# A change to a kernel

A Trainium2 kernel in raw Bass. Each change is traced through the code before it is run; then its result is given, and at the end why.

## The inputs

From the reference program:

~~~python
D_MODEL = 1024
BATCH = 1
SEQ = 256
DEPTH = 2
N_CONV_LAYERS = DEPTH // 2
N_ATTN_LAYERS = DEPTH - N_CONV_LAYERS
N_HEADS = 8
HEAD_DIM = D_MODEL // (2 * N_HEADS)
V_HEAD_DIM = 2 * HEAD_DIM
CONV_WIDTH = 31
FFN_CONV_WIDTH = 3
D_FF = ((8 * D_MODEL // 3 + 255) // 256) * 256
N_BUCKETS = 32
MAX_DISTANCE = 128
MAX_EXACT = N_BUCKETS // 2
Q_BLOCK = 128
EPS = 1e-6
N_MIXERS = 2
CHUNK = 64
RMS_EPS = 1e-6
RWKV_HEAD = 64
RWKV_HEADS = D_MODEL // RWKV_HEAD
DECAY_LORA = max(32, int(round(1.8 * D_MODEL ** 0.5 / 32)) * 32)
A_LORA = max(32, int(round(1.8 * D_MODEL ** 0.5 / 32)) * 32)
GATE_LORA = max(32, int(round(0.6 * D_MODEL ** 0.8 / 32)) * 32)
GN_EPS = 64e-5
N_SHIFT_MIX = 6
SGU_BLOCK = 128
D_SGU = D_MODEL
SGU_GROUPS = 8
SGU_GROUP_DIM = D_SGU // SGU_GROUPS
LN_EPS = 1e-5
D_FF_2 = -(-8 * D_MODEL // (3 * 256)) * 256
N_A = (DEPTH + 1) // N_MIXERS + (0 if N_MIXERS == 2 else 0)
N_B = DEPTH // N_MIXERS
_drawn_inputs = setup_inputs
def setup_inputs(seed=0):
    out = dict(first_inputs(seed))
    for name, value in second_inputs(seed + 1).items():
        if name != "x":
            out[name + "_2"] = value
    return out
def setup_inputs(seed=0):
    import zlib
    import numpy as np
    out = dict(_drawn_inputs(seed))
    spreads = {}
    factors = {'cm_b1': 2.966, 'rwkv_gn_b_2': 3.584, 'sgu_b_in_2': 4.847, 'sgu_ln_b_2': 8.0}
    for name, (base, spread) in spreads.items():
        noise = np.random.default_rng([zlib.crc32(name.encode()), seed]).standard_normal(out[name].shape)
        drawn = base * np.exp(spread * noise) if base else spread * noise
        out[name] = __import__('jax').numpy.asarray(drawn.astype(out[name].dtype))
    for name, factor in factors.items():
        out[name] = (out[name] * factor).astype(out[name].dtype)
    return out
~~~

## The kernel

This version passes the check below. Parts that the changes do not touch are left out, as marked.

~~~python
from contextlib import ExitStack
import math
import numpy as np
import concourse.bass as bass
from concourse import mybir
F32 = mybir.dt.float32
F32R = mybir.dt.float32r
ALU = mybir.AluOpType
ACT = mybir.ActivationFunctionType
AX_X = mybir.AxisListType.X
ds = bass.ds
P = 128
D = 1024
T = 256
DC = D // P
DFF = 2816
FC = DFF // P
TAPS = 31
PE_TAPS = 16
PAD = TAPS - 1
HEADS = 8
# ... lines 22 to 28 left out
RN = 64
LORA = 64
# ... lines 31 to 38 stand in the diff
    ("att_v", 8, KT), ("att_k", 8, KT), ("att_q", 8, KT), ("att_out", 8, KT),
    ("ffn1_up", 2 * FC, KT), ("ffn1_down", 16, KT_DOWN),
    ("rw_r", 8, KT), ("rw_k", 8, KT), ("rw_v", 8, KT), ("rw_out", 8, KT),
# ... lines 42 to 46 left out
START, COUNT, TILES, OWN = {}, {}, {}, {}
_at, _own = 0, {KT: 0, KT_DOWN: 0}
for _n, _c, _k in PHASES:
    START[_n], COUNT[_n], TILES[_n], OWN[_n] = _at, _c, _k, _own[_k]
    _at += _c
    _own[_k] += _c
# ... lines 53 to 82 stand in the diff
    ("ffn_dw", 2 * 3 * 2 * FC), ("ffn_dwb", 2 * 2 * FC),
    ("norm_g2", 64), ("mix", 48), ("w0", 8), ("a0", 8), ("k_k", 8), ("k_a", 8), ("r_k", 8),
    ("gn_w", 8), ("gn_b", 8), ("sgu_b_in", 16), ("sgu_ln_w", 8), ("sgu_ln_b", 8),
]
COL = {}
_at = 0
for _n, _c in PARAMS:
    COL[_n] = _at
    _at += _c
NPAR = _at
# ... lines 93 to 95 left out
_at = 0
for _n, _c in CONSTS:
# ... lines 98 to 122 left out
def program(nc, w8, w11, wmod, par, con, xin, relb, crow, lora_in, lora_out, sgu_ws, sgu_bs, out):
    scratch = nc.dram_tensor("rel_bias_rows", (HEADS, 384), F32, kind="Internal").ap()
    with ExitStack() as ctx:
        used = {}
        def S(name):
            if name not in used:
                used[name] = ctx.enter_context(nc.semaphore(name))
            return used[name]
        base = nc.sbuf_base + (-nc.sbuf_base) % 32
        top = [base]
        def fixed(name, shape, dt=F32):
            n = 4 * int(np.prod(shape[1:]))
            t = nc.alloc_sbuf_tensor_at(name, shape, dt, offset=top[0])
            top[0] += n + (-n) % 32
            return t
# ... lines 138 to 143 left out
        X = fixed("X", [P, DC, T])
        par_sb = fixed("par_sb", [P, NPAR])
# ... lines 146 to 148 left out
        inv = fixed("inv", [P, 2, T])
# ... lines 150 to 152 left out
        rgain = fixed("rgain", [P, 4, DC])
        mod_sums = fixed("mod_sums", [P, 96])
        small = fixed("small", [P, 32])
# ... lines 156 to 161 stand in the diff
            return nc.alloc_sbuf_tensor_at(name, shape, dt, offset=arena + (int(place * F) + plus) // 32 * 32)
        Y = at(0, "Y", [P, DC, T])
        SQ = at(1, "SQ", [P, DC, T])
        HT = at(1, "HT", [P, DC, T])
        OH = at(2, "OH", [P, DC, T], F32R)
        OL = at(3, "OL", [P, DC, T], F32R)
# ... lines 168 to 181 left out
        bias = at(11, "bias", [P, HEADS, T])
# ... lines 183 to 233 left out
        STAT = PS[4]
        def col(name, n=0):
            return par_sb[:, COL[name] + n:COL[name] + n + 1]
        def cols(name, n, m):
            return par_sb[:, COL[name] + n:COL[name] + n + m]
# ... lines 239 to 241 left out
        ident, ones, heads_ones = const("ident"), const("ones"), const("heads")
# ... lines 243 to 245 left out
        mm_done, evac_done = S("mm_done"), S("evac_done")
        mod_done = S("mod_done")
# ... lines 248 to 262 left out
        def banks_free(eng, tb, b):
            n = 4 * tb + b
            if tb == 0 or b == 0:
                eng.wait_ge(S("yc_copied"), n)
                eng.wait_ge(S("state_made"), min(n, 4))
            elif b == 1:
                eng.wait_ge(S("t_added"), 48)
                eng.wait_ge(S("x_copied"), 48)
            else:
                eng.wait_ge(S("yc_copied"), n - 1)
        block = ctx.enter_context(nc.Block())
        def wait(eng, sem, value):
# ... lines 275 to 282 stand in the diff
            if b - a > 1:
                with eng.Fori(a, b) as i:
                    body(i, False)
            elif b - a == 1:
                body(a, a == n - 1)
            if b < n and b >= a:
                body(b, True)
# ... lines 290 to 301 stand in the diff
            def add(self, ins):
                ins.then_inc(self.sem, 1)
                self.n += 1
            def sync(self, but=0):
                self.eng.wait_ge(self.sem, self.n - but)
            def link(self, ins):
                self.add(ins)
                self.sync()
# ... lines 310 to 317 stand in the diff
                src = w8 if kt == KT else w11
                wait(sp, lo_made, START[name] - 3 + r + 4 * i)
                sp.dma_start(raw[:, r, 0:kt * P], src[ds(OWN[name] + 4 * i + r, 1)].rearrange("a p n -> p (a n)")
# ... lines 321 to 327 stand in the diff
                sp.wait_ge(S("rows_stored"), 16)
                sp.wait_ge(mod_done, 96)
                skewed = bass.AP(tensor=scratch.tensor, offset=0, ap=[[1, P], [384, HEADS], [1, T]])
                sp.dma_start(biasrev[:], skewed).then_inc(S("bias_landed"), 16)
            def lora_weights():
                sp.wait_ge(evac_done, START["rw_r"])
                sp.dma_start(l1[:], lora_in.rearrange("p (c n) -> p c n", c=DC)).then_inc(S("lora_landed"), 16)
                sp.dma_start(l2[:], lora_out.rearrange("p (c n) -> p c n", c=3)).then_inc(S("lora_landed"), 16)
            def gating_weights():
                sp.wait_ge(evac_done, START["sgu_v"])
                sp.dma_start(wsr[:], sgu_ws.rearrange("p (g j) -> p g j", g=DC)).then_inc(S("sgu_landed"), 16)
                sp.dma_start(bsb[:].rearrange("p g i -> p (g i)"), sgu_bs.to_broadcast([P, D])
                             ).then_inc(S("sgu_landed"), 16)
            after_four = {"att_q": distance_biases, "rw_r": lora_weights,
# ... lines 342 to 348 stand in the diff
                    sp.dma_start(par_sb[:], par).then_inc(par_landed, 16)
            for r in range(LEAD):
# ... lines 351 to 357 stand in the diff
                    elif isinstance(i, int) and i == 0:
                        before = NAMES[max(NAMES.index(name) - 1, 0)]
                        rides = before, COUNT[before] // SLOTS - 1, r + 1
                    else:
                        rides = name, i - 1, r + 1
                    if rides[0] != name or r == SLOTS - 1 or not isinstance(i, int) or i:
                        load_riders(*rides)
            for name in NAMES:
                if name == "conv_down":
                    sp.dma_start(con_sb[:, EARLY:NCONST], con[:, EARLY:NCONST]).then_inc(S("rest_landed"), 16)
                    sp.dma_start(small[0:32, 16:24], relb).then_inc(S("rest_landed"), 16)
                if name in after_four:
                    body(name, 0)
# ... lines 371 to 377 stand in the diff
            sp.wait_ge(S("stored"), 16 * DC)
        @block.tensor
        def _(pe):
            def early_taps(c, q):
                pe.wait_ge(S("diags_made"), c + 1)
                pe.wait_ge(evac_done, 2 * c + 2)
                wait(pe, S("cv_ready"), c - 1)
# ... lines 385 to 387 left out
                                    start=(j == 0), stop=(j == PE_TAPS - 1))
                ins.then_inc(S("taps_done"), 1)
# ... lines 390 to 396 stand in the diff
                    for r in range(SLOTS):
                        u = start + 4 * i + r
                        k0 = kt * (r % 2) if down else 0
                        bank = PS[r - r % 2 if down else r]
                        pe.wait_ge(lo_made, u + 1)
                        if not (fresh and isinstance(i, int) and i == 0):
                            wait(pe, evac_done, u - 3)
                        elif r == 0:
                            pe.wait_ge(evac_done, start)
                        for k in range(kt):
                            if r == 0 or (down and r == 1):
                                pe.wait_ge(S("hidden_split") if down else operand_ready, ready_at[name] + k0 + k + 1)
                            w = slice(k * P, (k + 1) * P)
                            first = k == 0 and (not down or r % 2 == 0)
                            final = k == kt - 1 and (not down or r % 2 == 1)
# ... lines 412 to 417 stand in the diff
                bodies(pe, name, body, peel_first=(start == 0) or peel_first)
            def sum_chunks(ready, base, src, columns, done):
                for c in range(DC):
                    pe.wait_ge(ready, base + c + 1)
                    ins = pe.matmul(STAT[:, columns:columns + T], ones, src[:, c], start=(c == 0), stop=(c == DC - 1))
                ins.then_inc(done, 1)
# ... lines 424 to 440 stand in the diff
            pe.wait_ge(con_landed, 16)
            norm(0)
# ... lines 443 to 523 left out
            for j, (c0, width, bank, p0) in enumerate([(0, LORA, 0, 0), (LORA, LORA, 1, LORA), (2 * LORA, P, 2, 0),
                                                       (2 * LORA + P, P, 3, 0)]):
                src = min(j, 2)
# ... lines 527 to 756 left out
        def _(act):
# ... lines 758 to 763 left out
            def layer(name, evacuate, peel_first=False):
                start, kt, nxt = START[name], TILES[name], next_tiles(name)
                def body(i, last):
                    for r in range(SLOTS):
                        if not (last and r >= LEAD):
                            weights_hi(name, i, r, kt)
                        elif nxt:
                            weights_hi(name, i, r, nxt)
                        evacuate(i, r, start + 4 * i + r)
                bodies(act, name, body, peel_first=peel_first or start == 0, peel_last=(nxt != kt or start == 0))
            def copy_out(dst, func=ACT.Copy, b=None):
                def evacuate(i, r, u):
# ... lines 776 to 780 left out
                    else:
                        ins = act.activation(o, PS[r][:, 0:T], func, bias=par_sb[:, ds(COL[b[0]] + b[1] + c, 1)])
# ... lines 783 to 790 stand in the diff
                    act.wait_ge(mm_done, u + 1)
# ... lines 792 to 821 stand in the diff
                    x_root(n)
                for dst, shift, base in shifts:
                    for c in range(DC):
# ... lines 825 to 829 left out
                        ins.then_inc(S("oh_ready"), 1)
            pair0 = {n: FC * k for k, n in enumerate(UP)}
            flatpar = par_sb
            def conv_ffn_up(name, l):
                def evacuate(i, r, u):
# ... lines 835 to 840 left out
                    act.activation(tmp[:, kind, q], PS[r][:, 0:T], ACT.Identity, scale=flatpar[:, ds(w, 1)],
                                   bias=flatpar[:, ds(b, 1)]).then_inc(S("tap2_made"), 1)
# ... lines 843 to 874 left out
            def conv_up(i, r, u):
                if r % 2:
                    act.wait_ge(mm_done, u + 1)
                    c = 2 * i + r // 2
                    wait(act, evac_done, START["conv_up"] + 4 * i + r - 3)
                    act.activation(tmp[:, 0, r // 2], PS[r][:, 0:T], ACT.Sigmoid,
                                   bias=par_sb[:, ds(COL["cm_b1"] + DC + c, 1)]).then_inc(S("glu_gate"), 1)
# ... lines 882 to 885 left out
            for c in range(DC):
                act.wait_ge(S("cv_centred"), c + 1)
                act.activation(SQ[:, c], cv[:, c], ACT.Square).then_inc(S("cvsq_ready"), 1)
            take_root(root[:, 0], PS[6][:, 0:T], 1 / D, eps, S("cv_var"), 1, S("cvroot_ready"))
            for c in range(DC):
                act.wait_ge(S("cv_scaled"), c + 1)
# ... lines 892 to 902 stand in the diff
                if 4 * i + r == 1:
                    late_root(2)
            layer("att_v", values_root, peel_first=True)
            def query_hi(c):
                act.wait_ge(S("ht_ready"), 2 * DC + c + 1)
                act.activation(PH[:, c], HT[:, c], ACT.Identity, bias=mods[:, 48 + c:49 + c]).then_inc(S("oh_ready"), 1)
# ... lines 909 to 913 left out
            act.wait_ge(evac_done, START["att_q"])
# ... lines 915 to 918 left out
            for n in range(NA + 2):
                if n < NA:
# ... lines 921 to 923 left out
                    for c in range(2):
                        act.activation(pr[:, s, c, 0:nk], ss[:, s, c, 0:nk], ACT.Exp, scale=-1.0,
                                       bias=small[:, 8 + 2 * s + c:9 + 2 * s + c],
                                       accum_out=small[:, 12 + 2 * s + c:13 + 2 * s + c]).then_inc(S("att_exp"), 1)
                if 1 <= n <= NA:
# ... lines 929 to 931 left out
                    wait(act, S("pv_done"), m - 1)
                    act.activation(aT[:, m % 2, 0:nk], PS[4 + m % 2][:, 0:nk], ACT.Copy).then_inc(S("aT_copied"), 1)
                if n >= 2:
# ... lines 935 to 938 left out
                    if m % 2:
                        act.wait_ge(S("o_copied"), m + 1)
                        act.activation(SQ[:, m // 2], O[:, m // 2], ACT.Square).then_inc(S("osq_ready"), 1)
            take_root(root[0:HEADS, 0], PS[0][0:HEADS, 0:T], 1 / P, eps[0:HEADS], S("ostat_done"), 1, S("oroot_ready"))
# ... lines 943 to 953 stand in the diff
                for c in range(DC):
                    act.wait_ge(S("xt_ready"), DC * n + c + 1)
                    act.activation(dst[:, c], xt[:, c % 4], ACT.Copy).then_inc(S("xh_ready"), 1)
# ... lines 957 to 963 left out
            act.activation(root[LORA:P, 0], PS[1][LORA:P, 0:T], ACT.Copy).then_inc(S("lora1_used"), 1)
# ... lines 965 to 967 left out
            act.activation(inv[:, 0], PS[3][:, 0:T], ACT.Sigmoid).then_inc(S("lora1_used"), 1)
            for j in range(3 * DC):
                b, c = divmod(j, DC)
                act.wait_ge(S("lora2_done"), j + 1)
                src = PS[4 + j % 4][:, 0:T]
# ... lines 973 to 1052 left out
            for g in range(4):
                act.wait_ge(S("gn_centred"), g + 1)
                act.activation(GQ[:, 2 * g:2 * g + 2], Yc[:, 2 * g:2 * g + 2], ACT.Square).then_inc(S("gnsq_ready"), 1)
            take_root(root[0:RH, 0], PS[4][0:RH, 0:T], 1 / RN, gn_eps[0:RH], S("gnvar_done"), 1, S("gnroot_ready"))
# ... lines 1057 to 1067 stand in the diff
                act.wait_ge(S("gelu_input"), first + k + 1)
                act.activation(dst[:, k], tmp[:, k % 4, 0], ACT.Gelu, bias=col("sgu_b_in", (DC if dst is Vs_ else 0) + k)
                               ).then_inc(evac_done, 1)
# ... lines 1071 to 1078 left out
            def gate_norm(i, r, u):
                k = 4 * i + r
                gelu_out(Us_, DC, k)
                if k in (1, 2):
                    for c in range(4 * (k - 1), 4 * (k - 1) + 4):
                        act.wait_ge(S("sv_centred"), c + 1)
                        act.activation(SQ[:, c], Vs_[:, c], ACT.Square).then_inc(S("svsq_ready"), 1)
                if k == 4:
                    take_root(root[:, 0], PS[6][:, 0:T], 1 / D, ln_eps, S("sv_var"), 1, S("svroot_ready"))
                if k in (5, 6):
                    for c in range(4 * (k - 5), 4 * (k - 5) + 4):
                        act.wait_ge(S("v_scaled"), c + 1)
                        act.activation(Vs_[:, c], Vs_[:, c], ACT.Identity, bias=col("sgu_ln_b", c)).then_inc(S("vn_ready"), 1)
            layer("sgu_u", gate_norm, peel_first=True)
            for g in range(4):
                act.wait_ge(S("vnt_done"), g + 1)
                act.activation(VNT[:, g // 2, 4 * (g % 2):4 * (g % 2) + 4].rearrange("p g c -> p (g c)"),
                               PS[4 + g][:, :], ACT.Copy).then_inc(S("vnt_copied"), 1)
# ... lines 1097 to 1107 stand in the diff
            chain = Chain(dve, S("dve_chain"))
            stt = dve.scalar_tensor_tensor
# ... lines 1110 to 1115 left out
            def mod_unit(m, s, landed):
                dve.wait_ge(mod_landed[s], 16 * landed)
                stt(out=modraw[:, s], in0=modraw[:, s], scalar=1.0, in1=cond[:], op0=ALU.mult, op1=ALU.mult,
                    accum_out=mod_sums[:, ds(m, 1)]).then_inc(mod_done, 1)
            def layer(name, evacuate=None, peel_all=False, peel_first=False):
                start, kt, nxt = START[name], TILES[name], next_tiles(name)
                def body(i, last):
                    for r in range(SLOTS):
                        if not (last and r >= LEAD):
                            weights_lo(name, i, r, kt)
                        elif nxt:
                            weights_lo(name, i, r, nxt)
                        if evacuate:
                            evacuate(i, r, start + 4 * i + r)
                        for m, s, landed in riders(name, i, r):
                            mod_unit(m, s, landed)
                if peel_all:
                    for i in range(COUNT[name] // SLOTS):
                        body(i, i == COUNT[name] // SLOTS - 1)
                else:
                    bodies(dve, name, body, peel_first=peel_first, peel_last=(nxt != kt))
# ... lines 1137 to 1155 stand in the diff
                dve.wait_ge(S("oh_ready"), oh_count[0])
                stt(out=OL[:, c], in0=X[:, c], scalar=gain(c), in1=OH[:, c].bitcast(F32), op0=ALU.mult, op1=ALU.subtract
                    ).then_inc(operand_ready, 1)
            def late_inverse(n):
                invert(inv[:, 1], root[:, 1], S("xroot_ready"), n + 1)
            def low_part(src, h, l, c, shift=None):
                oh_count[0] += 1
                dve.wait_ge(S("oh_ready"), oh_count[0])
# ... lines 1164 to 1179 left out
            def par_gain(name, n):
                return lambda c: col(name, n + c)
            def own_gain(tile, n):
                return lambda c: tile[:, n, c:c + 1]
            def modulation(first, count, done):
                dve.wait_ge(mod_done, done)
                chain.link(dve.tensor_tensor(mods[:, first:first + count], mod_sums[:, first:first + count],
                                             cols("mod_b", first, count), ALU.add))
            def scale_gain(n, which):
                l, k = divmod(n, 2)
                chain.link(stt(out=ngain[:, n], in0=mods[:, 48 * l + 8 + 24 * k:48 * l + 16 + 24 * k], scalar=1.0,
                               in1=cols("norm_g", which, DC), op0=ALU.add, op1=ALU.mult))
            def gate_gain(n, which):
# ... lines 1193 to 1198 stand in the diff
                    dve.memset(upad[:, :, 0:PAD], 0.0).then_inc(S("upad_zero"), 1)
                if m == 9:
# ... lines 1201 to 1223 left out
            def conv_up(i, r, u):
# ... lines 1225 to 1230 left out
                dve.wait_ge(evac_done, u + 1)
# ... lines 1232 to 1234 left out
                first = PE_TAPS
# ... lines 1236 to 1244 left out
                chain.sync()
                chain.link(dve.tensor_tensor(cv[:, c], cv[:, c], sums[1], ALU.add))
# ... lines 1247 to 1252 stand in the diff
                    ).then_inc(S("cv_centred"), 1)
            invert(inv[:, 0], root[:, 0], S("cvroot_ready"), 1)
            for c in range(DC):
                stt(out=cv[:, c], in0=cv[:, c], scalar=col("cm_ln_g", c), in1=inv[:, 0], op0=ALU.mult, op1=ALU.mult
                    ).then_inc(S("cv_scaled"), 1)
                if c >= 3:
                    low_part(Y, OH, OL, c - 3)
# ... lines 1260 to 1269 stand in the diff
                              con_sb[0:HEADS, CCOL["future"]:CCOL["future"] + 384], ALU.add).then_inc(S("bias_rows"), 1)
            pair0 = {n: FC * k for k, n in enumerate(UP)}
            def product(q, pair, a, b):
                dve.wait_ge(S("silu_made"), pair + 1)
                wait(dve, S("hidden_split"), pair - 1)
                dve.tensor_tensor(tmp[:, 3, q], a, b, ALU.mult).then_inc(S("prod_made"), 1)
            def conv_ffn_up(name, l):
                units0 = 2 * FC * l
                def evacuate(i, r, u):
# ... lines 1279 to 1283 left out
                    stt(out=t[:, 1:], in0=PS[r][:, 0:T - 1], scalar=par_sb[:, ds(w + 2 * FC, 1)], in1=t[:, 1:],
                        op0=ALU.mult, op1=ALU.add).then_inc(S("tap1_made"), 1)
# ... lines 1286 to 1288 left out
                    if kind == 1:
                        dve.wait_ge(evac_done, u + 1)
                        product(q, pair0[name] + 2 * i + q, tmp[:, 2, q], tmp[:, 1, q])
                layer(name, evacuate, peel_first=(l == 0))
            def glu_up(name, n):
                def evacuate(i, r, u):
# ... lines 1295 to 1301 left out
                    dve.tensor_tensor(tmp[:, 0, q], PS[r - 1][:, 0:T], inv[:, 1], ALU.mult).then_inc(S("gate_scaled"), 1)
                    dve.tensor_tensor(tmp[:, 1, q], PS[r][:, 0:T], inv[:, 1], ALU.mult).then_inc(evac_done, 2)
                    dve.wait_ge(evac_done, u + 1)
# ... lines 1305 to 1316 stand in the diff
            def values_out(i, r, u):
                k = 4 * i + r
# ... lines 1319 to 1329 left out
                if c >= 2:
                    low_part(HT, PH, PL, c - 2, 48)
# ... lines 1332 to 1338 stand in the diff
                dve.wait_ge(S("vt_done"), g + 1)
                dve.tensor_copy(VT[:, g // 2, (g % 2) * 512:(g % 2 + 1) * 512], PS[4 + g][:, :]
# ... lines 1341 to 1348 left out
            dve.tensor_scalar(small[:, 7:8], small[:, 6:7], -LAMBDA_INIT, None, ALU.add).then_inc(S("lam_ready"), 1)
# ... lines 1350 to 1353 left out
            for n in range(NA + 1):
# ... lines 1355 to 1366 left out
                if n >= 1:
# ... lines 1368 to 1371 left out
                    wait(dve, S("aT_done"), m - 1)
                    chain.link(dve.tensor_scalar(aa[:, s, 0:nk], pr[:, s, 1, 0:nk], rs[:, 2 * s + 1:2 * s + 2], neg_lam,
                                                 ALU.mult, ALU.mult))
                    stt(out=aa[:, s, 0:nk], in0=pr[:, s, 0, 0:nk], scalar=rs[:, 2 * s:2 * s + 1], in1=aa[:, s, 0:nk],
                        op0=ALU.mult, op1=ALU.add).then_inc(S("att_probs"), 1)
            chain.link(dve.tensor_scalar(small[:, 0:1], col("subln_g"), 1.0 - LAMBDA_INIT, None, ALU.mult))
            dve.wait_ge(S("oroot_ready"), 1)
            dve.reciprocal(inv[0:HEADS, 0], root[0:HEADS, 0]).then_inc(S("oinv_ready"), 1)
            for c in range(DC + 2):
                if c < DC:
                    dve.wait_ge(S("o_spread"), c + 1)
                    stt(out=O[:, c], in0=O[:, c], scalar=small[:, 0:1], in1=PS[1 + c % 3][:, 0:T], op0=ALU.mult, op1=ALU.mult
                        ).then_inc(S("o_normed"), 1)
# ... lines 1385 to 1395 stand in the diff
                    ).then_inc(sem, 1)
            def mixed_operand(j, n, h, l):
# ... lines 1398 to 1478 left out
            def t_add(tb, step):
                b, w = step % 4, 2 << (step // 4)
                dve.wait_ge(S("tx_done"), 24 * tb + step + 1)
                src = [PS[2 + b % 2][:, 256 * h:256 * h + 256].rearrange("p (m w) -> p m w", w=w) for h in range(2)]
# ... lines 1483 to 1496 left out
            def state_out(tb, b):
# ... lines 1498 to 1501 left out
                first = 8 * (b // 2) + b % 2
# ... lines 1503 to 1527 left out
            for g in range(4):
                dve.wait_ge(S("gnsum_done"), g + 1)
                y = Yc[:, 2 * g:2 * g + 2].rearrange("p c t -> p (c t)")
                stt(out=y, in0=PS[g][:, :], scalar=-1 / RN, in1=y, op0=ALU.mult, op1=ALU.add).then_inc(S("gn_centred"), 1)
            dve.wait_ge(S("gnroot_ready"), 1)
            dve.reciprocal(inv[0:RH, 0], root[0:RH, 0]).then_inc(S("gninv_ready"), 1)
            for c in range(DC + 1):
                if c < DC:
# ... lines 1536 to 1539 left out
                    chain.link(stt(out=Yc[:, c], in0=Yc[:, c], scalar=col("gn_b", c), in1=BON[:, c], op0=ALU.add, op1=ALU.add))
                    dve.tensor_tensor(Yc[:, c], Yc[:, c], G_[:, c], ALU.mult).then_inc(S("yg_ready"), 1)
# ... lines 1542 to 1551 stand in the diff
                dve.tensor_tensor(tmp[:, k % 4, 0], PS[k % 4][:, 0:T], inv[:, 1], ALU.mult).then_inc(S("gelu_input"), 1)
            def gating_out(i, r, u):
# ... lines 1554 to 1581 left out
            for g in range(DC):
                dve.wait_ge(S("spatial_done"), g + 1)
                t = xt[:, g % 2].rearrange("p (n i) -> p n i", n=2)
                dve.tensor_tensor(t, PS[6 + g % 2][:, 0:T].rearrange("p (n i) -> p n i", n=2),
                                  bsb[:, g].unsqueeze(1).to_broadcast([P, 2, P]), ALU.add).then_inc(S("sgu_used"), 1)
                dve.wait_ge(S("sgu_used"), g + 1)
                dve.tensor_tensor(Us_[:, g], Us_[:, g], xt[:, g % 2], ALU.mult).then_inc(S("us_ready"), 1)
                if g:
# ... lines 1590 to 1614 stand in the diff
                    pair = FC * k + 2 * i + q
                    pool.wait_ge(S("prod_made"), pair + 1)
                    pool.tensor_copy(flatH[:, ds(2 * T * i + q * T, T)], tmp[:, 3, q]).then_inc(S("hidden_hi"), 1)
# ... lines 1618 to 1688 left out
def kernel(**inputs):
# ... lines 1690 to 1722 left out
    first = np.concatenate([a["rwkv_w1_2"][0], a["rwkv_a1_2"][0], np.pad(a["rwkv_g1_2"][0], ((0, 0), (0, rest)))], 1)
# ... lines 1724 to 1747 left out
~~~

## The check

Each version is built for the chip and then run in the instruction-level simulator with its race detector on. The run must end, and the outputs must be finite and agree with the reference within bounds. A version can fail by a data race, a semaphore race, a deadlock, NaN or inf, wrong values, a read of memory that it has not written, or a refusal by the build. The simulator fills memory that was never written with NaN and refuses most reads of bytes that still belong to an earlier tile.

## Change 1, to the kernel above

~~~diff
--- before.py
+++ after.py
@@ -31,8 +31,6 @@
 GATE = 160
 SLOTS = 4
 LEAD = 2
-LATE_NORMS = (2, 5, 6, 7)
-ADDED_BY_VECTOR = (2, 5, 7)
 KT, KT_DOWN = DC, FC // 2
 PHASES = [
     ("conv_up", 16, KT), ("conv_down", 8, KT), ("ffn0_up", 2 * FC, KT), ("ffn0_down", 16, KT_DOWN),
@@ -53,30 +51,30 @@
 UNITS = _at
 MOD_START = 2 * DC
 MODS = 12 * DC
-RIDE_AT = {8: ((0, 1), (2, 3), (4, 5), (6, 7)), 6: ((0, 1), (2,), (3, 4), (5,)), 4: ((0,), (1,), (2,), (3,)),
-           1: ((), (), (), (0,))}
-RIDES, LOADS_BEFORE = {}, {}
-_at, _loads = MOD_START, [MOD_START // SLOTS] * SLOTS
-for _n, _per, _slots in (("conv_up", 4, 4), ("conv_down", 6, 3), ("ffn0_up", 1, 1), ("ffn0_down", 8, 4),
-                         ("att_v", 4, 4), ("att_k", 1, 1)):
-    RIDES[_n] = (_at, _per, _slots)
-    LOADS_BEFORE[_n] = list(_loads)
-    _at += _per * (COUNT[_n] // SLOTS)
-    for _s in range(_slots):
-        _loads[_s] += _per // _slots * (COUNT[_n] // SLOTS)
+BESIDE_UNITS = {"conv_up": ([1, 1, 1, 1],) * 4, "conv_down": ([2, 1, 1, 0],) * 2, "ffn0_up": ([1, 0, 1, 0],) * (FC // 2),
+                "ffn0_down": ([2, 1, 2, 0],) * 4, "att_v": ([1, 1, 1, 1],) * 2, "att_k": ([1, 1, 1, 0],) * 2}
+LOOPED = "ffn0_up"
+BESIDE_AT, FIRST_BESIDE = {}, {}
+_at = MOD_START
+for _n, _rows in BESIDE_UNITS.items():
+    FIRST_BESIDE[_n] = _at
+    for _i, _row in enumerate(_rows):
+        for _r, _k in enumerate(_row):
+            BESIDE_AT[_n, _i, _r] = list(range(_at, _at + _k))
+            _at += _k
+MODS_AFTER = {_n: max(m for (k, _, _), v in BESIDE_AT.items() if k == _n for m in v) + 1 for _n in BESIDE_UNITS}
+LOOP_FIRST, LOOP_END = FIRST_BESIDE[LOOPED], MODS_AFTER[LOOPED]
+SLOT_OF = [(m - LOOP_FIRST) % 2 if LOOP_FIRST <= m < LOOP_END else m % SLOTS for m in range(MODS)]
+def landed_before(m, s):
+    return sum(SLOT_OF[k] == s for k in range(m))
 def riders(name, i, r):
-    if name not in RIDES:
+    if name not in BESIDE_UNITS:
         return []
-    first, per, slots = RIDES[name]
-    found = [(per * i + (first + j), j % slots, per // slots * i + (LOADS_BEFORE[name][j % slots] + j // slots + 1))
-             for j in RIDE_AT[per][r]]
-    return [x for x in found if not isinstance(i, int) or x[0] < MODS]
-SLOT_USERS = [m % SLOTS for m in range(MOD_START)]
-for _n in RIDES:
-    for _i in range(COUNT[_n] // SLOTS):
-        SLOT_USERS += [s for r in range(SLOTS) for _, s, _ in riders(_n, _i, r)]
+    if isinstance(i, int):
+        return [(m, SLOT_OF[m], landed_before(m, SLOT_OF[m]) + 1) for m in BESIDE_AT[name, i, r]]
+    return [(2 * i + m, SLOT_OF[m], i + (landed_before(LOOP_FIRST, SLOT_OF[m]) + 1)) for m in BESIDE_AT[name, 0, r]]
 def slot_free(m, s):
-    return max([k + 1 for k in range(m) if SLOT_USERS[k] == s], default=0)
+    return max([k + 1 for k in range(m) if SLOT_OF[k] == s], default=0)
 PARAMS = [
     ("mod_b", 96), ("norm_g", 64), ("cm_b1", 16), ("cm_dw", TAPS * 8), ("cm_dwb", 8),
     ("cm_ln_g", 8), ("cm_ln_b", 8), ("cm_b2", 8), ("kv_norm_g", 8), ("lam", 4), ("subln_g", 1),
@@ -156,6 +154,7 @@
         mid = fixed("mid", [P, 2, 16])
         mid_ka = fixed("mid_ka", [P, DC])
         dec = fixed("dec", [P, DC])
+        bgain = fixed("bgain", [P, DC])
         F = 8320
         arena = top[0]
         def at(place, name, shape, dt=F32, plus=0):
@@ -275,8 +274,12 @@
             if isinstance(value, int) and value <= 0:
                 return
             eng.wait_ge(sem, value)
-        def bodies(eng, name, body, peel_first=False, peel_last=False):
+        def bodies(eng, name, body, peel_first=False, peel_last=False, peel_all=False):
             n = COUNT[name] // SLOTS
+            if peel_all:
+                for i in range(n):
+                    body(i, i == n - 1)
+                return
             a, b = int(peel_first), n - int(peel_last)
             for i in range(min(a, n)):
                 body(i, i == n - 1)
@@ -290,12 +293,8 @@
         def next_tiles(name):
             k = NAMES.index(name) + 1
             return TILES[NAMES[k]] if k < len(NAMES) else None
-        def squares_added(n, of_x):
-            return (DC - 2) * (n + len([m for m in LATE_NORMS if m < n or (m == n and not of_x)]))
         def wait_x(eng, n, c):
-            mine = c in ADDED_BY_VECTOR
-            of = [k for k in range(DC) if (k in ADDED_BY_VECTOR) == mine]
-            eng.wait_ge(S("x_added_vector" if mine else "x_added_gpsimd"), len(of) * n + of.index(c) + 1)
+            eng.wait_ge(S("x_added"), DC // 2 * n + c // 2 + 1)
         class Chain:
             def __init__(self, eng, sem):
                 self.eng, self.sem, self.n = eng, sem, 0
@@ -310,8 +309,8 @@
         @block.sync
         def _(sp):
             sp.dma_start(cond[:], crow.to_broadcast([P, D])).then_inc(S("c_landed"), 16)
-            def load_mod(m, s, slots):
-                wait(sp, mod_done, slot_free(m, s) if isinstance(m, int) else m - (slots - 1))
+            def load_mod(m, s):
+                wait(sp, mod_done, slot_free(m, s) if isinstance(m, int) else m - 1)
                 sp.dma_start(modraw[:, s], wmod[ds(m, 1)].rearrange("a p n -> p (a n)")).then_inc(mod_landed[s], 16)
             def load_unit(name, i, r):
                 kt = TILES[name]
@@ -321,7 +320,7 @@
                              ).then_inc(raw_landed[r], 16)
             def load_riders(name, i, r):
                 for m, s, _ in riders(name, i, r):
-                    load_mod(m, s, RIDES[name][2])
+                    load_mod(m, s)
             def distance_biases():
                 sp.wait_ge(S("bias_rows"), 1)
                 sp.dma_start(scratch, xt[0:HEADS].rearrange("p a t -> p (a t)")[:, 0:384]).then_inc(S("rows_stored"), 16)
@@ -342,7 +341,7 @@
                           "sgu_v": gating_weights}
             sp.dma_start(X[:], xin.rearrange("p (c t) -> p c t", c=DC)).then_inc(x_landed, 16)
             for m in range(MOD_START):
-                load_mod(m, m % SLOTS, SLOTS)
+                load_mod(m, m % SLOTS)
                 if m == 0:
                     sp.dma_start(con_sb[:, 0:EARLY], con[:, 0:EARLY]).then_inc(con_landed, 16)
                 if m == 1:
@@ -351,7 +350,7 @@
                 load_unit("conv_up", 0, r)
             def body(name, i):
                 for r in range(SLOTS):
-                    if r >= LEAD or name != "conv_up" or not isinstance(i, int):
+                    if r >= LEAD or name != "conv_up" or not isinstance(i, int) or i:
                         load_unit(name, i, r)
                     if r == SLOTS - 1:
                         rides = name, i, 0
@@ -371,7 +370,8 @@
                     after_four[name]()
                     body(name, 1)
                 else:
-                    bodies(sp, name, lambda i, last: body(name, i), peel_first=True)
+                    bodies(sp, name, lambda i, last: body(name, i), peel_first=True,
+                           peel_all=(name in BESIDE_UNITS and name != LOOPED))
             for c in range(DC):
                 wait_x(sp, 7, c)
                 sp.dma_start(out[:, c * T:(c + 1) * T], X[:, c]).then_inc(S("stored"), 16)
@@ -390,7 +390,7 @@
             def between_conv_units(i, r):
                 if r % 2 == 0 and not (isinstance(i, int) and 2 * i + r // 2 == 0):
                     early_taps(2 * i + (r // 2 - 1), (r // 2 + 1) % 2)
-            def layer(name, oh, ol, between=None, peel_first=False, fresh=False):
+            def layer(name, oh, ol, between=None, peel_first=False, fresh=False, after_chunk=None):
                 kt, start = TILES[name], START[name]
                 down = kt == KT_DOWN
                 def body(i, last):
@@ -412,6 +412,8 @@
                             pe.matmul(bank[:, 0:T], lo[:, r, w], oh[:, k0 + k], start=first, stop=False)
                             pe.matmul(bank[:, 0:T], hi[:, r, w], ol[:, k0 + k], start=False, stop=False)
                             ins = pe.matmul(bank[:, 0:T], hi[:, r, w], oh[:, k0 + k], start=False, stop=final)
+                            if after_chunk and isinstance(i, int) and i == 0 and r == 0:
+                                after_chunk(k)
                         ins.then_inc(mm_done, 1)
                         if between:
                             between(i, r)
@@ -424,17 +426,20 @@
             def norm(n):
                 sum_chunks(S("xsq_ready"), DC * n, SQ, T, S("xstat_done"))
             def first_layer(name, n):
+                def stat(k):
+                    pe.wait_ge(S("xsq_ready"), DC * n + k + 1)
+                    return pe.matmul(STAT[:, T:2 * T], ones, Y[:, k], start=(k == 0), stop=(k == DC - 1))
+                def after_chunk(k):
+                    if k >= 2:
+                        stat(k - 2)
                 def between(i, r):
-                    if isinstance(i, int) and i == 0 and r == 1:
-                        pe.wait_ge(S("sq_added"), squares_added(n, True) + DC - 2)
-                        pe.matmul(STAT[:, T:2 * T], ones, Y[:, 0], start=True, stop=False)
-                        pe.wait_ge(S("xsq_ready"), DC * (n + 1))
-                        pe.matmul(STAT[:, T:2 * T], ones, Y[:, DC - 1], start=False, stop=True
-                                  ).then_inc(S("xstat_done"), 1)
-                layer(name, OH, OL, between, peel_first=True, fresh=True)
+                    if isinstance(i, int) and i == 0 and r == 0:
+                        stat(DC - 2)
+                        stat(DC - 1).then_inc(S("xstat_done"), 1)
+                layer(name, OH, OL, between, peel_first=True, fresh=True, after_chunk=after_chunk)
             def out_layer(name, oh, ol, n):
                 layer(name, oh, ol)
-                pe.wait_ge(S("sq_added"), squares_added(n, False) + DC - 2)
+                pe.wait_ge(S("sq_added"), (DC - 2) * (n + 1))
                 pe.matmul(STAT[:, 0:T], ones, SQ[:, 0], start=True, stop=False)
                 pe.wait_ge(S("ysq_ready"), DC * (n + 1))
                 pe.matmul(STAT[:, 0:T], ones, SQ[:, DC - 1], start=False, stop=True).then_inc(S("ystat_done"), 1)
@@ -783,8 +788,10 @@
                     ins.then_inc(evac_done, 1)
                 return evacuate
             flatY, flatSQ = (x[:].rearrange("p c t -> p (c t)") for x in (Y, SQ))
-            def with_square(down, biased=False):
+            def with_square(n, down, gain, biased=False):
                 act.preload_act_table(ACT.Sqrt)
+                if n < 4:
+                    act.wait_ge(S("gate_ready"), n + 1)
                 def evacuate(i, r, u):
                     if down and r % 2 == 0:
                         return
@@ -792,30 +799,37 @@
                     c = 2 * i + r // 2 if down else 4 * i + r
                     src = PS[r - 1 if down else r][:, 0:T]
                     if biased:
-                        b = par_sb[:, ds(COL["cm_b2"] + c, 1)]
-                        act.activation(flatSQ[:, ds(T * c, T)], src, ACT.Square, bias=b).then_inc(S("ysq_ready"), 1)
-                        act.activation(flatY[:, ds(T * c, T)], src, ACT.Identity, bias=b).then_inc(evac_done, 1)
+                        act.activation(flatSQ[:, ds(T * c, T)], src, ACT.Square, bias=par_sb[:, ds(COL["cm_b2"] + c, 1)]
+                                       ).then_inc(S("ysq_ready"), 1)
+                        act.activation(flatY[:, ds(T * c, T)], src, ACT.Identity, scale=gain(c), bias=bgain[:, ds(c, 1)]
+                                       ).then_inc(evac_done, 1)
                     else:
                         act.activation(flatSQ[:, ds(T * c, T)], src, ACT.Square).then_inc(S("ysq_ready"), 1)
-                        act.activation(flatY[:, ds(T * c, T)], src, ACT.Copy).then_inc(evac_done, 2 if down else 1)
+                        act.activation(flatY[:, ds(T * c, T)], src, ACT.Copy, scale=gain(c)
+                                       ).then_inc(evac_done, 2 if down else 1)
                 return evacuate
+            def par_gain(name, n):
+                return lambda c: par_sb[:, ds(COL[name] + n + c, 1)]
+            def own_gain(n):
+                return lambda c: rgain[:, n, ds(c, 1)]
             def take_root(dst, sums, mean, e, summed, count, done):
                 act.wait_ge(summed, count)
                 act.activation(dst, sums, ACT.Sqrt, scale=mean, bias=e).then_inc(done, 1)
             def scaled_hi(n, gain):
-                for c in range(DC):
+                for c in range(0, DC, 2):
                     wait_x(act, n - 1, c)
-                    act.activation(OH[:, c], X[:, c], ACT.Copy, scale=gain(c)).then_inc(S("oh_ready"), 1)
-                    act.activation(Y[:, c], X[:, c], ACT.Square).then_inc(S("xsq_ready"), 1)
+                    for k in (c, c + 1):
+                        act.activation(OH[:, k], X[:, k], ACT.Copy, scale=gain(k)).then_inc(S("oh_ready"), 1)
+                    act.activation(Y[:, c:c + 2], X[:, c:c + 2], ACT.Square).then_inc(S("xsq_ready"), 2)
             def late_root(n):
                 take_root(root[:, 1], STAT[:, T:2 * T], 1 / D, eps, S("xstat_done"), n + 1, S("xroot_ready"))
             def residual(n):
                 take_root(root[:, 0], STAT[:, 0:T], 1 / D, eps, S("ystat_done"), n + 1, S("yroot_ready"))
             def x_root(n):
-                for c in range(DC):
+                for c in range(0, DC, 2):
                     if n:
                         wait_x(act, n - 1, c)
-                    act.activation(SQ[:, c], X[:, c], ACT.Square).then_inc(S("xsq_ready"), 1)
+                    act.activation(SQ[:, c:c + 2], X[:, c:c + 2], ACT.Square).then_inc(S("xsq_ready"), 2)
                 take_root(root[:, 1], STAT[:, T:2 * T], 1 / D, eps, S("xstat_done"), n + 1, S("xroot_ready"))
             def norm(n, shifts=()):
                 if n:
@@ -892,11 +906,11 @@
                 act.activation(Y[:, c], cv[:, c], ACT.Silu, bias=col("cm_ln_b", c)).then_inc(S("cv_silu"), 1)
                 act.wait_ge(S("cv_silu"), c + 1)
                 act.activation(OH[:, c], Y[:, c], ACT.Copy).then_inc(S("oh_ready"), 1)
-            layer("conv_down", with_square(False, True))
+            layer("conv_down", with_square(0, False, own_gain(0), True))
             residual(0)
             norm(1, [(OH, 24, DC)])
             conv_ffn_up("ffn0_up", 0)
-            layer("ffn0_down", with_square(True))
+            layer("ffn0_down", with_square(1, True, own_gain(1)))
             residual(1)
             scaled_hi(2, lambda c: col("kv_norm_g", c))
             def values_root(i, r, u):
@@ -943,11 +957,11 @@
             for c in range(DC):
                 act.wait_ge(S("o_normed"), c + 1)
                 act.activation(OH[:, c], O[:, c], ACT.Copy).then_inc(S("oh_ready"), 1)
-            layer("att_out", with_square(False))
+            layer("att_out", with_square(2, False, own_gain(2)))
             residual(2)
             norm(3, [(OH, 48 + 24, 3 * DC)])
             conv_ffn_up("ffn1_up", 1)
-            layer("ffn1_down", with_square(True))
+            layer("ffn1_down", with_square(3, True, own_gain(3)))
             residual(3)
             norm(4)
             def mixed_hi(n, dst):
@@ -1057,11 +1071,11 @@
             for c in range(DC):
                 act.wait_ge(S("yg_ready"), c + 1)
                 act.activation(OH[:, c], Yc[:, c], ACT.Copy).then_inc(S("oh_ready"), 1)
-            layer("rw_out", with_square(False))
+            layer("rw_out", with_square(4, False, par_gain("norm_g2", DC)))
             residual(4)
             scaled_hi(5, lambda c: col("norm_g2", 2 * DC + c))
             glu_up("glu0_up", 5)
-            layer("glu0_down", with_square(True))
+            layer("glu0_down", with_square(5, True, par_gain("norm_g2", 3 * DC)))
             residual(5)
             scaled_hi(6, lambda c: col("norm_g2", 4 * DC + c))
             def gelu_out(dst, first, k):
@@ -1097,11 +1111,11 @@
             for c in range(DC):
                 act.wait_ge(S("us_ready"), c + 1)
                 act.activation(OH[:, c], Us_[:, c], ACT.Copy).then_inc(S("oh_ready"), 1)
-            layer("sgu_out", with_square(False))
+            layer("sgu_out", with_square(6, False, par_gain("norm_g2", 5 * DC)))
             residual(6)
             scaled_hi(7, lambda c: col("norm_g2", 6 * DC + c))
             glu_up("glu1_up", 7)
-            layer("glu1_down", with_square(True))
+            layer("glu1_down", with_square(7, True, par_gain("norm_g2", 7 * DC)))
             residual(7)
         @block.vector
         def _(dve):
@@ -1137,19 +1151,32 @@
             def invert(dst, src, rooted, count):
                 dve.wait_ge(rooted, count)
                 chain.link(dve.reciprocal(dst, src))
-            def residual(n, gain, next_gain=None):
+            def residual(n, next_gain=None):
                 invert(inv[:, 0], root[:, 0], S("yroot_ready"), n + 1)
-                for c in range(DC):
-                    stt(out=Y[:, c], in0=Y[:, c], scalar=gain(c), in1=inv[:, 0], op0=ALU.mult, op1=ALU.mult
-                        ).then_inc(S("y_scaled"), 1)
-                    if c in ADDED_BY_VECTOR:
-                        dve.wait_ge(S("y_scaled"), DC * n + c + 1)
-                        dve.tensor_tensor(X[:, c], X[:, c], Y[:, c], ALU.add).then_inc(S("x_added_vector"), 1)
-                    if next_gain and c >= 2:
-                        scaled_lo(c - 2, next_gain)
-                if next_gain:
-                    for c in (DC - 2, DC - 1):
-                        scaled_lo(c, next_gain)
+                pairs = DC // 2
+                def scale(p):
+                    dve.tensor_tensor(Y[:, 2 * p:2 * p + 2], Y[:, 2 * p:2 * p + 2],
+                                      inv[:, 0].unsqueeze(1).to_broadcast([P, 2, T]), ALU.mult).then_inc(S("y_scaled"), 1)
+                def add(p):
+                    dve.wait_ge(S("y_scaled"), pairs * n + p + 1)
+                    dve.tensor_tensor(X[:, 2 * p:2 * p + 2], X[:, 2 * p:2 * p + 2], Y[:, 2 * p:2 * p + 2], ALU.add
+                                      ).then_inc(S("x_added"), 1)
+                def low(p):
+                    if next_gain:
+                        for c in (2 * p, 2 * p + 1):
+                            scaled_lo(c, next_gain)
+                scale(0)
+                scale(1)
+                add(0)
+                add(1)
+                scale(2)
+                low(0)
+                add(2)
+                scale(3)
+                low(1)
+                add(3)
+                low(2)
+                low(3)
             oh_count = [0]
             def scaled_lo(c, gain):
                 oh_count[0] += 1
@@ -1193,6 +1220,9 @@
                 l, k = divmod(n, 2)
                 chain.link(dve.tensor_tensor(rgain[:, n], mods[:, 48 * l + 16 + 24 * k:48 * l + 24 + 24 * k],
                                              cols("norm_g", which, DC), ALU.mult))
+                if n == 0:
+                    chain.link(dve.tensor_tensor(bgain[:], rgain[:, 0], cols("cm_b2", 0, DC), ALU.mult))
+                dve.sem_inc(S("gate_ready"), 1)
             dve.wait_ge(S("cond_ready"), 1)
             for m in range(MOD_START):
                 if m == 4:
@@ -1247,6 +1277,8 @@
                 dve.wait_ge(S("taps_done"), c + 1)
                 dve.tensor_tensor(cv[:, c], PS[5 + 2 * (r // 2)][:, 0:T], cv[:, c], ALU.add).then_inc(S("cv_ready"), 1)
             layer("conv_up", conv_up, peel_all=True)
+            modulation(16, 16, 32)
+            gate_gain(0, DC)
             dve.wait_ge(S("cv_sum"), 1)
             for c in range(DC):
                 stt(out=cv[:, c], in0=STAT[:, 0:T], scalar=-1 / D, in1=cv[:, c], op0=ALU.mult, op1=ALU.add
@@ -1260,10 +1292,9 @@
             for c in range(DC - 3, DC):
                 low_part(Y, OH, OL, c)
             layer("conv_down", peel_all=True)
-            modulation(16, 24, 40)
+            residual(0)
+            modulation(32, 8, 40)
             scale_gain(1, 2 * DC)
-            gate_gain(0, DC)
-            residual(0, own_gain(rgain, 0))
             norm(1, [(own_gain(ngain, 1), OH, OL, 24)])
             dve.wait_ge(S("rows_done"), 1)
             dve.tensor_tensor(xt[0:HEADS].rearrange("p a t -> p (a t)")[:, 0:384], PS[6][0:HEADS, 0:384],
@@ -1305,12 +1336,13 @@
                     product(q, pair, tmp[:, 2, q], tmp[:, 1, q])
                 layer(name, evacuate, peel_first=True)
             conv_ffn_up("ffn0_up", 0)
-            layer("ffn0_down")
-            modulation(40, 32, 72)
+            modulation(40, 22, 62)
             gate_gain(1, 3 * DC)
+            layer("ffn0_down", peel_all=True)
+            residual(1, par_gain("kv_norm_g", 0))
+            modulation(62, 20, 82)
             scale_gain(2, 4 * DC)
             gate_gain(2, 5 * DC)
-            residual(1, own_gain(rgain, 1), par_gain("kv_norm_g", 0))
             def normed_out(dst, k):
                 dve.wait_ge(mm_done, START["att_v" if dst is V else "att_k"] + k + 1)
                 dve.tensor_tensor(dst[:, k], PS[k % 4][:, 0:T], inv[:, 1], ALU.mult).then_inc(evac_done, 1)
@@ -1332,7 +1364,7 @@
             layer("att_k", queries_input, peel_all=True)
             for c in (DC - 2, DC - 1):
                 low_part(HT, PH, PL, c, 48)
-            modulation(72, 24, 96)
+            modulation(82, 14, 96)
             scale_gain(3, 6 * DC)
             gate_gain(3, 7 * DC)
             for g in range(4):
@@ -1385,11 +1417,11 @@
                 if c >= 2:
                     low_part(O, OH, OL, c - 2)
             layer("att_out")
-            residual(2, own_gain(rgain, 2))
+            residual(2)
             norm(3, [(own_gain(ngain, 3), OH, OL, 48 + 24)])
             conv_ffn_up("ffn1_up", 1)
             layer("ffn1_down")
-            residual(3, own_gain(rgain, 3))
+            residual(3)
             norm(4, [(par_gain("norm_g2", 0), None, None, None)])
             def mixed(dst, j, c, sem):
                 stt(out=dst, in0=XX[:, c], scalar=col("mix", DC * j + c), in1=H[:, c], op0=ALU.mult, op1=ALU.add
@@ -1542,10 +1574,10 @@
                 if c >= 1:
                     low_part(Yc, OH, OL, c - 1)
             layer("rw_out")
-            residual(4, par_gain("norm_g2", DC), par_gain("norm_g2", 2 * DC))
+            residual(4, par_gain("norm_g2", 2 * DC))
             glu_up("glu0_up", 5)
             layer("glu0_down")
-            residual(5, par_gain("norm_g2", 3 * DC), par_gain("norm_g2", 4 * DC))
+            residual(5, par_gain("norm_g2", 4 * DC))
             def gelu_input(k, start):
                 dve.wait_ge(mm_done, start + k + 1)
                 dve.wait_ge(evac_done, start + k - 3)
@@ -1590,25 +1622,17 @@
                     low_part(Us_, OH, OL, g - 1)
             low_part(Us_, OH, OL, DC - 1)
             layer("sgu_out")
-            residual(6, par_gain("norm_g2", 5 * DC), par_gain("norm_g2", 6 * DC))
+            residual(6, par_gain("norm_g2", 6 * DC))
             glu_up("glu1_up", 7)
             layer("glu1_down")
-            residual(7, par_gain("norm_g2", 7 * DC))
+            residual(7)
         @block.gpsimd
         def _(pool):
-            def add_squares(x, ready, n, of_x):
+            def add_up(n):
                 for c in range(1, DC - 1):
-                    pool.wait_ge(ready, DC * n + c + 1)
-                    wait(pool, S("sq_added"), squares_added(n, of_x) + c - 1)
-                    pool.tensor_tensor(x[:, 0], x[:, 0], x[:, c], ALU.add).then_inc(S("sq_added"), 1)
-            def add_up(n):
-                add_squares(SQ, S("ysq_ready"), n, False)
-                for c in range(DC):
-                    if c not in ADDED_BY_VECTOR:
-                        pool.wait_ge(S("y_scaled"), DC * n + c + 1)
-                        pool.tensor_tensor(X[:, c], X[:, c], Y[:, c], ALU.add).then_inc(S("x_added_gpsimd"), 1)
-                if n + 1 in LATE_NORMS:
-                    add_squares(Y, S("xsq_ready"), n + 1, True)
+                    pool.wait_ge(S("ysq_ready"), DC * n + c + 1)
+                    wait(pool, S("sq_added"), (DC - 2) * n + c - 1)
+                    pool.tensor_tensor(SQ[:, 0], SQ[:, 0], SQ[:, c], ALU.add).then_inc(S("sq_added"), 1)
             flatH, flatL = (x[:].rearrange("p c t -> p (c t)") for x in (GH, GL))
             def split_hidden(k):
                 def step(i, q):
~~~

### Trace

1. Hunks in order.
 - Constants: `LATE_NORMS`, `ADDED_BY_VECTOR` and `RIDES` go. `BESIDE_UNITS`, `SLOT_OF`, `landed_before` and a new `riders` arrive.
 - `bgain` [P, 8] is added to the fixed area. `bodies` gains `peel_all`. `wait_x` now waits on `x_added`, four increments per residual.
 - SP: `load_mod` waits `m - 1` in the loop, the `load_unit` condition changes, and `peel_all` covers all rider phases but `ffn0_up`.
 - PE: in `first_layer` the norm-square matmuls on `STAT[:, T:2T]` become eight, one per chunk, and move from after unit 1 to unit 0, the last two right after it. The `sq_added` target becomes 6(n+1).
 - ACT: the gain is folded into the write of Y, `gate_ready` is new, and squares go in pairs with `xsq_ready` += 2.
 - DVE: `residual` works in pairs and does all X adds, `modulation` is regrouped, and `gate_gain` makes `bgain` and raises `gate_ready`.
 - GpSimd keeps only the sums of SQ.

2. Rider totals. Starting from 16: conv_up 4×4 gives 32, conv_down 2×4 gives 40, ffn0_up 11×2 gives 62, ffn0_down 4×5 gives 82, att_v 2×4 gives 90, att_k 2×3 gives 96. These match `modulation` targets 32, 40, 62, 82 and 96, and DVE calls each after the phase that makes its last unit.

3. Does the looped formula name the right unit, slot and landing count? Row 0 of ffn0_up is [40] at r=0 and [41] at r=2.
 - DVE at i=1, r=0: m=42, slot 0. `landed_before(40, 0)` is 10, so landed is 12. Slot 0 received ten loads, then m=40, then m=42, so 12 is right.
 - Last trip i=10 is peeled and int: m=60, slot 0, preceded by 10 loads plus 40..58 (ten), giving 21. The formula also gives 21.
 - m=62 goes back to slot 2, previous user 38, `slot_free` 39. m=64 has slot 0, previous user 60, `slot_free` 61.

4. Can SP overwrite a slot, or hang? In the loop at i, r=1 the rider is (i-1, 2), m=2i+39, waiting for `mod_done` 2i+38. The previous user is m-2=2i+37, which completes as increment 2i+38. At i=1 the wait is 40, stronger than needed, but units through 39 ride conv_down and are already issued. At i=1, r=3, m=42 waits for 41, so unit 40 must be consumed in DVE step 0, which needs raw units only through 2; SP has issued through 7. In ffn0_down, m waits for m-4, which lies in an earlier step; SP is three units ahead and DVE's `weights_lo` reaches two. No cycle forms.

5. Are any loads skipped or symbolic outside the loop? The added `or i` makes conv_up blocks 1 to 3, now ints, load r=0 and 1; block 0 keeps the preloaded two. DVE has `peel_all` for conv_up, conv_down, ffn0_down and att_k. The att_v call is left out; with two blocks, any peeled first block makes both ints. The printed lines do not show otherwise.

6. Are the mods written before use? `gate_gain(0)` reads mods 16..23 after `modulation(16, 16, 32)`. The shift at 24 is covered too. `scale_gain(1)` reads 32..39 after `modulation(32, 8, 40)`. `gate_gain(1)` reads 40..47, `scale_gain(2)` 56..63, `gate_gain(2)` 64..71, `scale_gain(3)` 80..87 and `gate_gain(3)` 88..95, each covered by then.

7. `gate_ready` comes from `dve.sem_inc`, a sequencer operation, which the Trainium skill's PSUM page warns is no completion signal. Here `chain.link` puts a wait on the completed write of `rgain` (and of `bgain` when n is 0) before it, so the increment follows the data. ACT waits 1 to 4. Gate 0 is raised before `cv_centred`, gate 1 after ffn0_up, gate 2 before att_v, gate 3 after att_k: none depends on the ACT layer that waits for it.

8. Arithmetic. Squares are taken of the unscaled output (with `cm_b2` when biased). Y becomes gain·src, or gain·src + gain·cm_b2, and DVE multiplies by the inverse root. That equals the former gain·y·inv. A [P, 1] pointer scale on `ACT.Copy` is the form `scaled_hi` has, and the ScalarE page allows pointer scale and bias.

9. `residual` order: scale 0, 1, add 0, 1, scale 2, low 0, add 2, scale 3, low 1, add 3, low 2, 3. `add(p)` waits `y_scaled` 4n+p+1, which closes DVE's own read after write. `low(0)` needs OH 0 and 1, which ACT makes after `x_added` 4n+1, already issued; `low(1)` needs add 1, `low(2)` add 2, `low(3)` add 3. No wait points forward. The X read in `scaled_lo` follows the add through `oh_ready`, since ACT waited on `x_added`. The inverse broadcast is an ordinary DVE input in SBUF.

10. Does ACT's square overwrite Y early? It waits for the pair's `x_added`, and that add was Y's last reader. PE's `stat(k)` waits `xsq_ready` 8n+k+1; increments of two give at least 8n+2 for k=0 and 8n+8 for k=6 and 7. GpSimd no longer touches Y or X. The next write to Y is an output layer's evacuation after a later `mm_done`; the TensorE page has matmuls complete in program order, so the stat reads are finished.

11. Might `STAT` collide? It is PS[4]; the unit uses PS[0]. ACT reads `STAT[:, 0:T]` for `yroot` before it issues the squares, in a strict FIFO, and `stat(0)` waits for one of those squares. `start=True` clears bits over the bank, but the `ystat` group is finished, and unit 0's open sum is in another bank. `stat(0..5)` run after k=2..7 and 6, 7 in `between(0, 0)`, so `xstat_done` rises once. `late_root` waits for that before reading, and the next `ystat` write follows squares ACT issues later.

12. At k=2 PE waits for operand chunk 2, then squares of pair 0; ACT made those before OH 2. For the final pair ACT needs only add 3, so PE, ACT and DVE have no loop among them.

13. Sums of SQ: GpSimd adds 6 per norm, and PE waits 6(n+1), then `ysq_ready` 8(n+1). Its `c - 1` self-wait with base 6n orders each accumulation after the previous one. `x_root` rewrites SQ only after `x_added`, which lies behind `ystat_done`. `bgain` costs 32 bytes and keeps the arena's 32-byte alignment.

14. No fault emerges. The riskiest new access is PE reading individual Y chunks in mid-unit; `pe.wait_ge(S("xsq_ready"), DC * n + k + 1)` closes it. Residual doubt lies in the att_v call and in aliases whose lines are left out. The forecast is a pass.

Verdict before the run: it passes the check (chance of passing: 83 in 100).

### Result

The version passed the check. It also gave the right result on a Trainium2 chip.

## Why change 1 passed

A near version deadlocked:

~~~text
DeadlockException: Deadlock detected!
simulate(): machine quiescent with 9 timeline(s) still parked — deadlock:
  Core 0: ACT waits for SP, SP waits for DVE, DVE waits for ACT.
  The program has branches, so an instruction said to be still to come may never run.
  Core 0: ACT is stuck at I-6996 (EventSemaphore, just before kernel.py:768): raw_landed0 (Sem100) is 16 and must be >= 32. SP I-217 (DMACopy, kernel.py:319) would add 16, but comes 13 instructions after I-193, where SP is stuck; 41 more instructions would add to it.
[cut]
~~~

From that version to this one:

~~~diff
--- before.py
+++ after.py
@@ -351,5 +351,5 @@
             def body(name, i):
                 for r in range(SLOTS):
-                    if r >= LEAD or name != "conv_up" or not isinstance(i, int):
+                    if r >= LEAD or name != "conv_up" or not isinstance(i, int) or i:
                         load_unit(name, i, r)
                     if r == SLOTS - 1:
~~~

The easiest place to break was the loading of raw slots 0 and 1 in `conv_up`. Before the change SP ran that phase with `peel_first=True` only. Block 0 was then the only integer trip, and the other blocks passed `not isinstance(i, int)`. `peel_all` now makes blocks 1 to 3 plain integers, so the old condition would be false for r = 0 and 1 in all four blocks. Only the two preloaded units would ever arrive there during `conv_up`. The added `or i` is true for 1, 2 and 3, which restores those loads and leaves block 0 to the preload.

The near version lacks just that `or i`. Its message has ACT stuck with `raw_landed0` at 16 where it "must be >= 32": slot 0 landed once, and ACT wants the second load. The SP copy that would add 16 sits behind I-193. There SP waits for DVE and DVE for ACT, which closes the cycle. Which semaphore holds SP is cut from the message; a wait on `lo_made` or `mod_done` is likely. The rule comes from the code: each slot use needs its own load, and the condition decides by the type of `i`.

The trace in hindsight. The forecast was right. Step 5 decided it: it saw that blocks 1 to 3 are now integers and that `or i` keeps their loads.

One false detail, harmless. Step 4: "In ffn0_down, m waits for m-4". For m = 62 and 63 the previous slot users are 38 and 39, so the waits are 39 and 40; m-4 holds from 64 on. Step 3 already had 38 for m = 62.

Step 4's "reaches two" rested on `weights_lo`, whose body is left out, and step 5 on the `att_v` call, also left out. The passing run settles in the simulator the slot, landing and aliasing doubts; the separate correct chip run settles that the result is right there.

To carry over. When a loop that passed a symbolic index is unrolled into Python integers, check every `isinstance(i, int)` test in its body for each new integer trip, and count loads per slot against the waits on them.
